# A change to a kernel

A Trainium2 kernel in raw Bass. Each change is traced through the code before it is run; then its result is given, and at the end why.

## The inputs

From the reference program:

~~~python
D_MODEL = 1024
BATCH = 1
SEQ = 512
DEPTH = 2
N_EVEN = (DEPTH + 1) // 2
N_ODD = DEPTH // 2
F32 = jnp.float32
NORM_EPS = 1e-6
D_FF = 2816
CONV_WIDTH = 4
LRU_WIDTH = D_MODEL // 2
LRU_BLOCKS = 8
LRU_BLOCK = LRU_WIDTH // LRU_BLOCKS
LRU_C = 8.0
RWKV_WIDTH = D_MODEL // 2
RWKV_HEADS = 8
RWKV_HEAD_DIM = RWKV_WIDTH // RWKV_HEADS
DECAY_RANK = 64
ICLR_RANK = 64
GATE_RANK = 128
RWKV_GN_EPS = 64e-5
SHIFT_WIDTH = 3 * RWKV_WIDTH + DECAY_RANK + ICLR_RANK + GATE_RANK
AB_IN = 2 * LRU_WIDTH + SHIFT_WIDTH
AB_MIX = LRU_WIDTH + RWKV_WIDTH
DN_HEADS = 8
DN_HEAD_DIM = 128
DN_WIDTH = DN_HEADS * DN_HEAD_DIM
DN_CHUNK = 64
C_IN = 4 * DN_WIDTH + 2 * DN_HEADS
kernel_name = 'hybrid_rglru_rwkv7_gdn_macaron'
~~~

The reference program's inputs, by name, type and shape:

~~~text
x: float32 [1, 512, 1024]
ffn_norm: float32 [2, 2, 1024]
ffn_w_gate: float32 [2, 2, 1024, 2816]
ffn_w_up: float32 [2, 2, 1024, 2816]
ffn_w_down: float32 [2, 2, 2816, 1024]
mix_norm: float32 [2, 1024]
final_norm: float32 [1024]
ab_w_in: float32 [1, 1024, 2816]
lru_conv_w: float32 [1, 4, 512]
lru_conv_b: float32 [1, 512]
lru_gate_a_w: float32 [1, 8, 64, 64]
lru_gate_a_b: float32 [1, 512]
lru_gate_x_w: float32 [1, 8, 64, 64]
lru_gate_x_b: float32 [1, 512]
lru_a_param: float32 [1, 512]
rwkv_mu: float32 [1, 1792]
rwkv_w0: float32 [1, 512]
rwkv_w2: float32 [1, 64, 512]
rwkv_a0: float32 [1, 512]
rwkv_a2: float32 [1, 64, 512]
rwkv_g2: float32 [1, 128, 512]
rwkv_k_k: float32 [1, 512]
rwkv_k_a: float32 [1, 512]
rwkv_r_k: float32 [1, 8, 64]
rwkv_ln_w: float32 [1, 512]
rwkv_ln_b: float32 [1, 512]
ab_w_out: float32 [1, 1024, 1024]
c_w_in: float32 [1, 1024, 4112]
dn_conv_w: float32 [1, 4, 3072]
dn_A_log: float32 [1, 8]
dn_dt_bias: float32 [1, 8]
dn_norm: float32 [1, 128]
c_w_out: float32 [1, 1024, 1024]
~~~

## The kernel

This version passes the check below. Parts that the changes do not touch are left out, as marked.

~~~python
from contextlib import ExitStack, contextmanager
import concourse.bass as bass
import numpy as np
from concourse import mybir
ALU = mybir.AluOpType
ACT = mybir.ActivationFunctionType
F32 = mybir.dt.float32
F32R = mybir.dt.float32r
P = 128
SEQ = 512
D_MODEL = 1024
D_FF = 2816
# ... lines 13 to 18 left out
C_ORDER = [b + h for p in range(4) for b in (8, 0, 16) for h in (2 * p, 2 * p + 1)] + list(range(24, 32))
CHUNK = 64
NCHUNK = SEQ // CHUNK
TT = SEQ // P
# ... lines 23 to 26 left out
EPS = 1e-6
# ... lines 28 to 39 left out
NPARAM = sum(n for _, n in PARAMS.values())
# ... lines 41 to 45 left out
    same = s // CHUNK == t // CHUNK
# ... lines 47 to 55 left out
        self.eng, self.sem, self.base, self.n = eng, sem, 0, 0
# ... lines 57 to 66 left out
        self.name, self.sem, self.base = name, sem, base
    def __call__(self, n):
        return self.sem, self.base + n
def layout(inputs):
# ... lines 71 to 73 left out
    def blocks(w):
        k, n = w.shape
        return np.ascontiguousarray(w.reshape(k // P, P, n // P, P).transpose(2, 1, 0, 3)).reshape(n // P, P, k)
# ... lines 77 to 106 left out
def hybrid_trunk_kernel(nc, x, params, const, w_gate, w_up, w_down, ab_in, ab_out, lru_a, lru_x,
                        rwkv_wa, rwkv_g, c_in, c_tail, c_out, out, plan=("ffn0", "ab", "ffn1", "ffn2", "c", "ffn3")):
    units, base = [], {}
    for phase in plan:
# ... lines 111 to 123 left out
    n_norms = len(plan) + 1
    norm_cols = []
    for phase in plan:
# ... lines 127 to 132 left out
    with ExitStack() as ctx:
# ... lines 134 to 136 left out
        def at(name, offset, shape, dtype=F32):
# ... lines 138 to 141 left out
        X_AT = 0
        H_AT = X_AT + KB * SEQ
# ... lines 144 to 146 left out
        TMP_AT = WS_AT + 2 * SPLIT * UNIT
        RSTD_AT = TMP_AT + 4 * SEQ
        ACC_AT = RSTD_AT + SEQ
        CONST_AT = ACC_AT + SEQ
        PARAM_AT = CONST_AT + NCONST
        X = at("X", X_AT, [P, KB, SEQ])
        H = at("H", H_AT, [P, 2, KB, SEQ], F32R)
        H_PARTS = (H[:, 0], H[:, 1])
        HF = at("HF", H_AT, [P, KB, SEQ])
# ... lines 156 to 159 left out
        US = at("US", TMP_AT + 2 * SEQ, [P, 2, SEQ])
        RSTD = at("RSTD", RSTD_AT, [P, SEQ])
        ACC = at("ACC", ACC_AT, [P, SEQ])
        CST = at("CST", CONST_AT, [P, NCONST])
        PRM = at("PRM", PARAM_AT, [P, NPARAM])
        def con(name):
            i = CONSTS.index(name) * P
            return CST[:, i:i + P]
        def half(name):
            i = len(CONSTS) * P + HALVES.index(name) * CHUNK
            return CST[:, i:i + CHUNK].unsqueeze(1).to_broadcast([P, NCHUNK, CHUNK])
        def par(name, i=0):
            c = PARAMS[name][0] + i
            return PRM[:, c:c + 1]
        BANK = [ctx.enter_context(nc.psum_tensor(f"bank{i}", [P, SEQ], F32)) for i in range(8)]
        GATE, UP, DOWN, SQ = BANK[0:2], BANK[2:4], BANK[4:6], BANK[6]
        def sem(name):
            return ctx.enter_context(nc.semaphore(name))
# ... lines 178 to 187 left out
        x_ready, sq_ready, acc_ready = pair_of("x_ready"), pair_of("sq_ready"), pair_of("acc_ready")
        hw_ready, hhi_ready, h_ready = pair_of("hw_ready"), pair_of("hhi_ready"), pair_of("h_ready")
        sum_ready, rms_ready, rstd_ready = sem("sum_ready"), sem("rms_ready"), sem("rstd_ready")
# ... lines 191 to 215 left out
        SH = at("SH", ACT_AT + 2 * Q, [P, NCHUNK, 4, CHUNK])
# ... lines 217 to 220 left out
        INV = [{k: at(f"{k}{b}", RAW_AT + (5 * b + n) * SEQ, [P, NCHUNK, CHUNK]) for n, k in enumerate(("TT", "TM", "XX", "XT", "IU"))}
               for b in range(2)]
        TKM = [at(f"TKM{b}", TMP_AT + b * SEQ, [P, NCHUNK, CHUNK]) for b in range(2)]
        MKM = [at(f"MKM{b}", TMP_AT + (2 + b) * SEQ, [P, NCHUNK, CHUNK]) for b in range(2)]
        TMPQ = quad("TMPQ", TMP_AT)
        PAD = at("PAD", TMP_AT, [P, 2, 516])
        DIFF = at("DIFF", TMP_AT + 2 * 516, [P, SEQ])
        SPARE_AT = (PARAM_AT + NPARAM + 7) // 8 * 8
        G2 = at("G2", SPARE_AT, [P, SEQ])
        SMALL = at("SMALL", SPARE_AT + SEQ, [P, 16, 4])
        PEND = at("PEND", SPARE_AT + SEQ + 64, [P, 4, NCHUNK])
        SDEC = at("SDEC", SPARE_AT + SEQ + 96, [P, 4, CHUNK])
        LRU_SCALE = SMALL[:, 15, :]
        LRU_NSCALE = SMALL[:, 14, :]
        z_read = sem("z_read")
        small_weights, pad_zero = sem("small_weights"), sem("pad_zero")
        sp_act, sp_vec = sem("sp_act"), sem("sp_vec")
        conv_ready, silu_done, gate_mm, gate_read = sem("conv_ready"), sem("silu_done"), sem("gate_mm"), sem("gate_read")
        lru_sq, lru_u2, lru_root, ya_ready, ya_hi, ya_lo, ya_kept = (sem("lru_sq"), sem("lru_u2"), sem("lru_root"),
# ... lines 240 to 257 left out
        def c_unit(name, k, n=TT):
# ... lines 259 to 265 left out
        for s in range(2):
            k = 20 + 10 * s
            CS.append({
                "DT": c_unit(f"c_DT{s}", k), "ATT": c_unit(f"c_ATT{s}", k + 1),
                "OTOK": c_unit(f"c_OTOK{s}", k + 1),
                "TT": c_unit(f"c_TT{s}", k + 2),
                "UW": at(f"c_UW{s}", ACT_AT + (k + 2) * UW_, [P, TT, 2 * P]),
                "NS": c_unit(f"c_NS{s}", (35, 34)[s], 3),
                "MT": c_unit(f"c_MT{s}", k + 6, 2),
                "RHS": at(f"c_RHS{s}", ACT_AT + (k + 7) * UW_, [P, TT, 2 * P]),
                "KDT": c_unit(f"c_KDT{s}", k + 9),
            })
        def both(name, k):
            return at(name, ACT_AT + k * UW_, [P, NCHUNK, CHUNK])
        C_TM, C_XT, C_IU, C_U21, C_TTH, C_XX = (both("c_TM", 23), both("c_XT", 33), both("c_IU", 26), both("c_U21", 26),
                                                both("c_TTH", 34), both("c_XX", 35))
        XTF_C = at("c_XTF", ACT_AT + 24 * UW_, [P, 2 * TT, P])
        KSQ = [at(f"KSQ{s}", ACT_AT + (40 + s) * UW_, [P, SEQ]) for s in range(2)]
        QSQ = [at(f"QSQ{s}", ACT_AT + (42 + s) * UW_, [P, SEQ]) for s in range(2)]
        OSQ = [at(f"OSQ{s}", ACT_AT + (20 + 10 * s) * UW_, [P, TT, P]) for s in range(2)]
# ... lines 286 to 288 left out
        TL = at("TL", SPARE_AT + 3 * P, [P, 20, TT, HEADS])
        SC = at("SC", SPARE_AT, [P, 10, 2, TT])
# ... lines 291 to 322 left out
        c_tm, c_xt1, c_x1, c_u_mm, c_iu, c_xx_mm, c_xx, c_xt, c_xt32_mm, c_xt32 = (again(k) for k in (
# ... lines 324 to 338 left out
        def flat(t):
            return t[:, :, :].rearrange("p a b -> p (a b)")
# ... lines 341 to 347 left out
        def _(sp):
# ... lines 349 to 352 left out
            sp.dma_start(PRM[:, :], params).then_inc(x_landed[0], 16)
            for i in range(KB // 2):
                sp.dma_start(X[:, 2 * i:2 * i + 2, :], x[:, 2 * i:2 * i + 2, :]).then_inc(x_landed[i], 16)
# ... lines 356 to 392 left out
            for m in range(KB):
                sp.wait_ge(out_ready, m + 1)
                sp.dma_start(out[m], HF[:, m, :]).then_inc(stored, 16)
            sp.wait_ge(stored, 16 * KB)
        @block.tensor
        def _(pe):
# ... lines 399 to 421 left out
            def norm_sum(n):
                if n == 0:
                    pe.wait_ge(landed, 16)
                pe.wait_ge(acc_ready[0], 4 * (n + 1))
                pe.wait_ge(acc_ready[1], 3 * (n + 1))
                pe.wait_ge(sq_ready[1], 4 * (n + 1))
                if n:
                    pe.wait_ge(rms_ready, n)
                pe.matmul(SQ[:, :], con("ones"), ACC[:, :], start=True, stop=False)
                pe.matmul(SQ[:, :], con("ones"), US[:, 1, :], start=False, stop=True).then_inc(sum_ready, 1)
# ... lines 432 to 483 left out
            for phase in plan:
# ... lines 485 to 499 left out
                if phase == "ab":
# ... lines 501 to 524 left out
                    for b in range(4):
                        pe.wait_ge(z_read, AB_BLOCKS)
                        pe.wait_ge(kk_sq, 4)
                        pe.matmul(BANK[(6, 7, 0, 1)[b]][:, :], con("ones_half"), KKSQ[:, b, :], start=True, stop=True).then_inc(norm_sum_mm, 1)
                    for b in range(4):
                        pe.wait_ge(low_read, 5 + b)
                        pe.wait_ge(bon_in, b + 1)
                        pe.matmul(BANK[2 + b][:, :], con("ones_half"), T2[:, b, :], start=True, stop=True).then_inc(bon_mm, 1)
# ... lines 533 to 617 left out
                    outputs(NCHUNK - 1, range(4))
                    pe.wait_ge(low_ready, 2)
                    for b in range(4):
                        pe.wait_ge(out_read, b + 1)
                        pe.matmul(BANK[b][:, :], con("ones_half"), YF[:, b, :], start=True, stop=True).then_inc(mean_mm, 1)
                    for b in range(4):
                        pe.wait_ge(out_sq_ready, b + 1)
                        pe.wait_ge(dev_ready, b + 1)
                        pe.matmul(BANK[4 + b][:, :], con("ones_half"), TMPQ[:, b, :], start=True, stop=True).then_inc(out_sq_mm, 1)
# ... lines 627 to 636 left out
                if phase == "c":
# ... lines 638 to 645 left out
                    def tail_products():
                        pe.wait_ge(*c_tail_lo(1))
                        pe.wait_ge(rms_ready, n + 1)
# ... lines 649 to 653 left out
                    def tail_token_major():
                        pe.wait_ge(*tf_ready(1))
                        for j in range(TT):
                            tr = pe.transpose(BANK[7][:, j * 16:(j + 1) * 16], TF[0:2 * HEADS, j * P:(j + 1) * P],
                                              con("ident")[0:2 * HEADS, 0:2 * HEADS])
                        tr.then_inc(c_tail_mm.sem, 1)
                    def decay_sums():
                        pe.wait_ge(*c_decay(1))
                        flat_g = TL[:, 3].rearrange("p t h -> p (t h)")
                        pe.matmul(BANK[7][:, 128:160], con("causal"), flat_g, start=True, stop=True)
                        pe.matmul(BANK[7][:, 192:224], con("ones"), flat_g, start=True, stop=True).then_inc(gcum_mm.sem, 1)
                    def banks(s):
                        return BANK[2 + 3 * s:5 + 3 * s]
                    def key_norms(p):
                        for s in range(2):
                            pe.wait_ge(*c_ksq(2 * p + s + 1))
                            for j in range(TT):
                                k = 4 * s + j
                                mm = pe.matmul(banks(1)[0][:, k:k + 1], KSQ[s][:, j * P:(j + 1) * P], con("ones")[:, 0:1],
                                               start=True, stop=True)
                            mm.then_inc(c_kn_mm.sem, 1)
                    def query_norms(p):
                        if p:
                            pe.wait_ge(*c_qw(2 * p - 1))
                        for s in range(2):
                            pe.wait_ge(*c_qsq(2 * p + s + 1))
                            for j in range(TT):
                                k = 4 * s + j
                                mm = pe.matmul(banks(0)[1][:, k:k + 1], QSQ[s][:, j * P:(j + 1) * P], con("ones")[:, 0:1],
                                               start=True, stop=True)
                            mm.then_inc(c_qn_mm.sem, 1)
                    lo, hi = slice(0, CHUNK), slice(CHUNK, P)
                    blocks = [(r, e, slice(e * CHUNK, (e + 1) * CHUNK)) for e in range(NCHUNK) for r in (lo, hi)]
                    def heads_back(p):
                        for s in range(2):
                            b0 = banks(s)[0]
                            pe.wait_ge(*c_otok(2 * p + s + 1))
                            for j in range(TT):
                                tr = pe.transpose(b0[:, j * P:(j + 1) * P], CS[s]["OTOK"][:, j, :], con("ident"))
                            tr.then_inc(c_ot_mm.sem, 1)
                    def core(p):
                        K, QQ, V = KQV[p % 2]
                        cols = [slice(j * P, (j + 1) * P) for j in range(TT)]
# ... lines 697 to 704 left out
                        for s in range(2):
# ... lines 706 to 709 left out
                            for j, c in enumerate(cols):
                                mm = pe.matmul(b2[:, c], GSUM[:, j, h:h + 1].to_broadcast([P, P]), con("ident"), start=True, stop=True)
# ... lines 712 to 714 left out
                        for s in range(2):
# ... lines 716 to 718 left out
                            for c in cols:
                                tr = pe.transpose(b2[:, c], K[s][:, c], con("ident"))
# ... lines 721 to 732 left out
                        def values_turned():
                            for s in range(2):
# ... lines 735 to 737 left out
                                for c in cols:
                                    tr = pe.transpose(b2[:, c], V[s][:, c], con("ident"))
                                tr.then_inc(c_vtr_mm.sem, 1)
                        u_bank, x_bank, t_bank = banks(0)[1], banks(1)[1], banks(0)[0]
                        for l in range(5):
                            pe.wait_ge(*c_tm(6 * p + l + 2))
                            if l == 0:
                                pe.wait_ge(*c_x1(p + 1))
                            else:
                                pe.wait_ge(*c_xx(5 * p + l))
                            for r, e, c in blocks:
                                mm = pe.matmul(u_bank[r, c], C_TM[r, e, :], C_XX[r, e, :], start=True, stop=True)
                            mm.then_inc(c_u_mm.sem, 1)
                            slot()
                            if l == 0 and p:
                                heads_back(p - 1)
                            if l == 1:
                                query_products()
                            if l == 2:
                                values_turned()
                            pe.wait_ge(*c_iu(5 * p + l + 1))
                            if l:
                                pe.wait_ge(*c_xt(4 * p + l))
                            for r, e, c in blocks:
                                mm = pe.matmul(x_bank[r, c], C_XT[r, e, :], C_IU[r, e, :], start=True, stop=True)
                            mm.then_inc(c_xx_mm.sem, 1)
                            if l == 4:
                                if p:
                                    pe.wait_ge(*c_o(2 * p))
                                for r, e, c in blocks:
                                    mm = pe.matmul(t_bank[r, c], C_IU[r, e, :], C_XT[r, e, :], start=True, stop=True)
                                mm.then_inc(c_xt32_mm.sem, 1)
                            slot()
                        pe.wait_ge(*c_xx(5 * p + 5))
                        for s in range(2):
                            for j in range(TT):
                                e = TT * s + j
                                mm = pe.matmul(u_bank[hi, e * CHUNK:(e + 1) * CHUNK], CS[s]["TT"][lo, j, hi], C_XX[lo, e, :],
                                               start=True, stop=True)
# ... lines 777 to 782 left out
                        for e in range(NCHUNK):
                            mm = pe.matmul(x_bank[lo, e * CHUNK:(e + 1) * CHUNK], C_U21[hi, e, :], XTF_C[hi, e, hi],
# ... lines 785 to 788 left out
                        for s in range(2):
# ... lines 790 to 794 left out
                            for j in range(TT):
                                mm = pe.matmul((b0, b1)[j // 2][:, j % 2 * 2 * P:(j % 2 + 1) * 2 * P], XTF_C[:, TT * s + j, :],
# ... lines 797 to 839 left out
                    for g in range(32):
                        slot()
                        if g == 3:
                            norm_sum(n)
# ... lines 844 to 862 left out
                             rows[-1] == KB - 1, ready=head_split if m < 2 else None, at_col=rows[0], done=rows[-1] == KB - 1)
                    for m in range(2):
                        mixed_rows(m, range(6))
                    heads_back(3)
                    for m in range(2):
                        mixed_rows(m, (6, 7))
                    for m in range(2, KB):
                        mixed_rows(m, range(KB))
            norm_sum(n_norms - 1)
        @block.scalar
        def _(act):
            def split_hi(c, i):
                cols = units[c][1]
                act.wait_ge(w_landed[c % RING], 16 * (c // RING + i + 1))
                if fits(c + 4 * i - SPLIT + 1):
                    act.wait_ge(unit_done, c + 4 * i - SPLIT + 1)
                act.activation(WS[:, 0, c % SPLIT, 0:cols], RAW[:, c % RING, 0:cols], ACT.Copy).then_inc(hi_ready, 1)
            def residual(n, i, j):
                act.wait_ge(x_ready[j], KB // 2 * n + i + 1)
                if j == 0 and fits(KB // 2 * n + i):
                    act.wait_ge(acc_ready[0], KB // 2 * n + i)
                if j == 1 and fits(3 * n + i):
                    act.wait_ge(acc_ready[1], 3 * n + i)
                    if n:
                        act.wait_ge(sum_ready, n)
                act.activation(US[:, j, :], X[:, 2 * i + j, :], ACT.Square).then_inc(sq_ready[j], 1)
                if n < n_norms - 1:
                    act.wait_ge(hw_ready[j], KB // 2 * n + i + 1)
                    act.activation(H[:, 0, 2 * i + j, :], GS[:, j, :], ACT.Copy).then_inc(hhi_ready[j], 1)
            def root(n):
                act.wait_ge(sum_ready, n + 1)
                if n:
                    last_use(act, plan[n - 1])
                act.activation(RSTD[:, :], SQ[:, :], ACT.Sqrt, bias=EPS, scale=1.0 / D_MODEL).then_inc(rms_ready, 1)
# ... lines 897 to 900 left out
            def ffn_hi(phase, i, j):
                q = ffn_index[phase] * (FB // 2) + i
                act.wait_ge(prod_ready[j], q + 1)
                act.activation(A[:, 0, 2 * i + j, :], US[:, j, :], ACT.Copy).then_inc(ahi_ready[j], 1)
# ... lines 905 to 920 left out
            for phase in plan:
                split_hi(base[phase] + 2, 0)
                root(norm_of[phase])
                if phase.startswith("ffn"):
# ... lines 925 to 951 left out
                        ffn_act(phase, i, j)
                        split_hi(up_last + 2 * j + 3, 0)
                        ffn_hi(phase, i, j)
                    with act.Fori(0, KB // 2 - 1) as i:
                        for j in range(2):
                            down(i, j)
                    for j in range(2):
                        down(KB // 2 - 1, j)
                if phase == "ab":
                    n, u0 = norm_of[phase], base[phase]
                    ap = PRM[:, PARAMS["lru_a_param"][0]:PARAMS["lru_a_param"][0] + 4]
                    step.link(act.activation(SMALL[:, 0, :], ap, ACT.Abs))
                    act.activation(SMALL[:, 1, :], SMALL[:, 0, :], ACT.Exp, scale=-1.0).then_inc(sp_act, 1)
                    act.wait_ge(sp_vec, 1)
                    act.activation(SMALL[:, 3, :], SMALL[:, 2, :], ACT.Ln).then_inc(sp_act, 1)
                    for t in range(AB_BLOCKS):
# ... lines 968 to 972 left out
                        if t in (9, 11):
                            k = (t - 9) // 2
                            for b in range(4):
                                act.wait_ge(gate_mm, 4 * k + b + 1)
                                act.activation((RG, IG)[k][:, b, :], BANK[2 + b][:, :], ACT.Sigmoid,
                                               bias=par(("lru_gate_a_b", "lru_gate_x_b")[k], b)).then_inc(gate_read, 1)
                        if t == 13:
                            act.wait_ge(gate_read, 4)
                            act.wait_ge(sp_vec, 2)
                            for b in range(4):
                                step.inc(act.activation(LA[:, b, :], RG[:, b, :], ACT.Exp, scale=LRU_NSCALE[:, b:b + 1]))
                            for b in range(4):
                                step.inc(act.activation(LU[:, b, :], RG[:, b, :], ACT.Tanh, scale=LRU_SCALE[:, b:b + 1]))
                            step.wait()
                            act.activation(RG[:, :, :], LA[:, :, :], ACT.Square).then_inc(lru_sq, 1)
                        if t == 15:
                            act.wait_ge(lru_u2, 1)
                            act.activation(LU[:, :, :], LU[:, :, :], ACT.Sqrt).then_inc(lru_root, 1)
# ... lines 991 to 994 left out
                    for b in range(4):
                        act.activation(KKSQ[:, b, :], KF[:, b, :], ACT.Square, scale=par("rwkv_k_k", b)).then_inc(kk_sq, 1)
                    for k in range(2):
                        for b in range(4):
                            act.wait_ge(small_mm, 4 * k + b + 1)
                            act.activation((SIG, AL)[k][:, b, :], BANK[2 + b][:, :], ACT.Sigmoid,
                                           bias=par(("rwkv_w0", "rwkv_a0")[k], b)).then_inc(low_read, 1)
                    act.wait_ge(norm_sum_mm, 4)
                    act.wait_ge(cum_ready, 1)
                    act.activation(PINV[:, :, :], CUM[:, :, :], ACT.Exp, scale=DECAY_C).then_inc(exp_ready, 1)
                    act.wait_ge(exp_ready, 1)
                    act.wait_ge(cum_ready, 2)
                    act.activation(CUM[:, :, :], CUM[:, :, :], ACT.Exp, scale=-DECAY_C).then_inc(exp_ready, 1)
                    act.activation(CPRE[:, :, :], CPRE[:, :, :], ACT.Exp, scale=-DECAY_C).then_inc(exp_ready, 1)
                    act.wait_ge(ss_max, 4)
                    step.link(act.activation(TMPQ[:, :, :], TMPQ[:, :, :], ACT.Ln, scale=float(2.0 ** 20)))
                    act.activation(TMPQ[:, :, :], TMPQ[:, :, :], ACT.Exp, scale=-0.5,
                                   bias=float(10 * np.log(2.0))).then_inc(inv_norm_ready, 1)
# ... lines 1013 to 1017 left out
                    for k, dst in enumerate((VT, KT, BT)):
                        for j in range(TT):
# ... lines 1020 to 1044 left out
                    act.activation(TMPQ[:, :, :], TMPQ[:, :, :], ACT.Exp, scale=-0.5).then_inc(decay_ready, 1)
# ... lines 1046 to 1048 left out
                if phase == "c":
# ... lines 1050 to 1053 left out
                    def piece():
# ... lines 1055 to 1058 left out
                        if k == 1 and 0 <= t < 24:
# ... lines 1060 to 1063 left out
                            act.activation(c_place(t)[:, :], PAD[:, t % 2, 3:3 + SEQ], ACT.Copy,
                                           scale=par("dn_conv_w", 72 + C_ORDER[t])).then_inc(c_tap.sem, 1)
                        u = t - 1
                        if k == 2 and 0 <= u < C_BLOCKS:
# ... lines 1068 to 1070 left out
                            act.activation(TANH[:, :], c_place(u)[:, :] if u < 24 else c_place(u), ACT.Tanh,
                                           scale=0.5).then_inc(c_tanh.sem, 1)
# ... lines 1073 to 1087 left out
                    lo, hi = slice(0, CHUNK), slice(CHUNK, P)
                    def roots(p):
# ... lines 1090 to 1096 left out
                        if p < 4:
                            act.activation(SQK, LNK, ACT.Exp, scale=0.5, bias=float(np.log(0.5))).then_inc(c_sqk.sem, 1)
                        if p:
                            act.activation(RN, RN, ACT.Exp, scale=-0.5).then_inc(c_rn.sem, 1)
                    def heads_back(p):
                        for s in range(2):
                            act.wait_ge(*c_ot_mm(2 * p + s + 1))
                            act.activation(O[:, 2 * p + s, :], banks(s)[0][:, :], ACT.Copy, scale=par("dn_norm")).then_inc(c_o.sem, 1)
                    def banks(s):
                        return BANK[2 + 3 * s:5 + 3 * s]
                    def core(p):
# ... lines 1108 to 1115 left out
                        for s in range(2):
                            act.wait_ge(*c_tt(2 * p + s + 1))
                            for r in (lo, hi):
                                act.activation(C_TTH[r, TT * s:TT * (s + 1), :], CS[s]["TT"][r, :, r], ACT.Copy).then_inc(c_tth.sem, 1)
# ... lines 1120 to 1127 left out
                        u_bank, x_bank, t_bank = banks(0)[1], banks(1)[1], banks(0)[0]
                        for l in range(5):
# ... lines 1130 to 1135 left out
                            act.activation(C_XX[:, :, :], halves(x_bank[:, :]), ACT.Copy).then_inc(c_xx.sem, 1)
                            if l == 0 and p:
                                heads_back(p - 1)
                            if l == 4:
                                act.wait_ge(*c_xt32_mm(p + 1))
                                act.wait_ge(*c_xtf_zero(1))
                                for r in (hi, lo):
                                    act.activation(XTF_C[r, :, r], halves(t_bank[r, :]), ACT.Copy).then_inc(c_xt32.sem, 1)
                            piece()
                        act.wait_ge(*c_u21_mm(p + 1))
                        act.activation(C_U21[hi, :, :], halves(u_bank[hi, :]), ACT.Copy, scale=-1.0).then_inc(c_u21.sem, 1)
                        piece()
                        act.wait_ge(*c_xt64_mm(p + 1))
                        act.activation(XTF_C[lo, :, hi], halves(x_bank[lo, :]), ACT.Copy).then_inc(c_xt64.sem, 1)
                        piece()
                        for s in range(2):
                            b0, b1, b2 = banks(s)
                            for k in range(2):
                                act.wait_ge(*c_solve_mm(4 * p + 2 * s + k + 1))
                                for j in (2 * k, 2 * k + 1):
                                    ins = act.activation(CS[s]["UW"][:, j, :], (b0, b1)[k][:, j % 2 * 2 * P:(j % 2 + 1) * 2 * P],
                                                         ACT.Copy, scale=BR2[p % 2][:, s, j:j + 1])
# ... lines 1158 to 1169 left out
                        for s in range(2):
                            b0, b1, b2 = banks(s)
                            act.wait_ge(*c_out_mm(2 * p + s + 1))
                            for j in range(TT):
# ... lines 1174 to 1179 left out
                    for g in range(32):
                        piece()
                        if g == 18:
                            act.wait_ge(*tail_scaled(2))
                            step.link(act.activation(TL[:, 5], TL[:, 4], ACT.Abs))
                            act.activation(TL[:, 6], TL[:, 5], ACT.Exp, scale=-1.0).then_inc(al_act.sem, 1)
                            al = PARAMS["dn_A_log"][0]
                            act.activation(TL[:, 9, 0, :], PRM[:, al:al + HEADS], ACT.Exp).then_inc(al_act.sem, 1)
# ... lines 1188 to 1202 left out
                if phase in ("ab", "c"):
                    c0 = base[phase] + (AB_BLOCKS if phase == "ab" else C_BLOCKS)
                    act.wait_ge(mixer_done[phase], 1)
                    for m in range(KB):
                        if c0 + m + 2 < n_units:
                            split_hi(c0 + m + 2, 0)
                        residual(norm_of[phase] + 1, m // 2, m % 2)
            root(n_norms - 1)
        @block.gpsimd
        def _(pool):
            def residual(n, i, j):
                pool.wait_ge(sq_ready[j], KB // 2 * n + i + 1)
                if j == 0 and fits(3 * n + i):
                    pool.wait_ge(acc_ready[1], 3 * n + i)
                if j == 1:
                    pool.wait_ge(acc_ready[0], KB // 2 * n + i + 1)
                pool.tensor_tensor(ACC[:, :], ACC[:, :], US[:, j, :], ALU.add).then_inc(acc_ready[j], 1)
            def clear(n):
                if n:
                    pool.wait_ge(sum_ready, n)
                pool.memset(ACC[:, :], 0.0).then_inc(acc_clear, 1)
# ... lines 1224 to 1232 left out
            def pool_inverse(q):
                for z in range(2):
# ... lines 1235 to 1239 left out
                    step.link(pool.tensor_tensor(w["TM"][:, :, :], w["TT"][:, :, :], half("pair1"), ALU.mult))
                    pool.tensor_tensor(w["XT"][:, :, :], half("ident"), w["TM"][:, :, :],
                                       ALU.subtract).then_inc(xt1_ready[z], 1)
                for l in range(5):
                    for z in range(2):
# ... lines 1245 to 1249 left out
                        pool.tensor_tensor(w["TM"][:, :, :], w["TT"][:, :, :], half(f"pair{2 << l}"),
# ... lines 1251 to 1253 left out
            for phase in plan:
# ... lines 1255 to 1257 left out
                if phase == "c":
                    pool.wait_ge(unit_done, base[phase])
                    pool.memset(XTF_C[:, :, :], 0.0).then_inc(c_xtf_zero.sem, 1)
                    for p in range(HEADS // 2):
                        def pairs(m):
                            pool.tensor_tensor(C_TM[:, :, :], C_TTH[:, :, :], half(f"pair{m}"), ALU.mult).then_inc(c_tm.sem, 1)
# ... lines 1264 to 1290 left out
        def _(vec):
# ... lines 1292 to 1301 left out
            def residual_add(n, i, j, bank, factor, done):
                vec.wait_ge(unit_done, done)
                vec.scalar_tensor_tensor(X[:, 2 * i + j, :], bank[:, :], factor, X[:, 2 * i + j, :],
                                         ALU.mult, ALU.add).then_inc(x_ready[j], 1)
# ... lines 1306 to 1317 left out
            def inverse_root(n):
                vec.wait_ge(rms_ready, n + 1)
                vec.reciprocal(RSTD[:, :], RSTD[:, :]).then_inc(rstd_ready, 1)
# ... lines 1321 to 1327 left out
            def product(phase, i, j):
# ... lines 1329 to 1331 left out
                vec.tensor_tensor(US[:, j, :], GS[:, j, :], US[:, j, :], ALU.mult).then_inc(prod_ready[j], 1)
# ... lines 1333 to 1361 left out
            for phase in plan:
                split_lo(base[phase] + 2, 0)
                inverse_root(norm_of[phase])
                vec.wait_ge(rstd_ready, norm_of[phase] + 1)
# ... lines 1366 to 1396 left out
                if phase == "ab":
# ... lines 1398 to 1401 left out
                    vec.wait_ge(sum_ready, n + 1)
# ... lines 1403 to 1421 left out
                    for t in range(AB_BLOCKS):
# ... lines 1423 to 1428 left out
                        vec.tensor_tensor(z, BANK[t % 2][:, :], RSTD[:, :], ALU.mult).then_inc(z_read, 1)
# ... lines 1430 to 1442 left out
                        if t >= 8:
# ... lines 1444 to 1449 left out
                            vec.scalar_tensor_tensor(dst, DIFF[:, :], par("rwkv_mu", mu), z,
                                                     ALU.mult, ALU.add).then_inc(p_ready, 1)
                            vec.wait_ge(p_ready, t - 7)
                        if t == 14:
                            vec.wait_ge(lru_sq, 1)
                            vec.scalar_tensor_tensor(flat(LU), flat(RG), 1.0, flat(LU), ALU.add, ALU.mult).then_inc(lru_u2, 1)
# ... lines 1456 to 1544 left out
                    for c in range(NCHUNK):
                        if c:
                            g = GT[:, :, c * CHUNK:(c + 1) * CHUNK]
                            vec.wait_ge(predict_mm, c)
                            vec.tensor_tensor(g, g, BANK[0][:, 0:4 * CHUNK].rearrange("p (b v) -> p b v", v=CHUNK),
                                              ALU.add).then_inc(predict_added, 1)
                        if c < NCHUNK - 1:
# ... lines 1552 to 1557 left out
                            vec.tensor_tensor(SH[:, c + 1, :, :], SDEC[:, :, :],
                                              BANK[3][:, 0:4 * CHUNK].rearrange("p (b v) -> p b v", v=CHUNK),
                                              ALU.add).then_inc(state_ready, 1)
                            vec.wait_ge(state_ready, c + 1)
                    for b in range(4):
                        vec.wait_ge(out_mm, b + 1)
                        vec.tensor_tensor(YF[:, b, :], BANK[4 + b][:, :], YI[:, b, :], ALU.add).then_inc(out_read, 1)
                    for b in range(4):
                        vec.wait_ge(mean_mm, b + 1)
                        vec.wait_ge(out_read, b + 1)
                        vec.scalar_tensor_tensor(DF[:, b, :], BANK[b][:, :], -1.0 / CHUNK, YF[:, b, :],
                                                 ALU.mult, ALU.add).then_inc(dev_ready, 1)
# ... lines 1570 to 1578 left out
                    for b in range(4):
# ... lines 1580 to 1582 left out
                        vec.scalar_tensor_tensor(YF[:, b, :], DF[:, b, :], par("rwkv_ln_b", b), BANK[b][:, :],
                                                 ALU.add, ALU.mult).then_inc(mixed_ready, 1)
# ... lines 1585 to 1590 left out
                if phase == "c":
                    n, u0 = norm_of[phase], base[phase]
                    vec.wait_ge(h_ready[1], KB // 2 * (n + 1))
                    vec.wait_ge(sum_ready, n + 1)
# ... lines 1595 to 1598 left out
                    def tail():
# ... lines 1600 to 1605 left out
                        vec.tensor_tensor(TL[:, 4], TL[:, 11], PRM[:, db:db + HEADS].unsqueeze(1).to_broadcast([P, TT, HEADS]),
                                          ALU.add).then_inc(tail_scaled.sem, 1)
# ... lines 1608 to 1620 left out
                        step.link(vec.tensor_tensor(TL[:, 15], TL[:, 15], TL[:, 16], ALU.add))
                        vec.wait_ge(*al_act(2))
                        vec.scalar_tensor_tensor(TL[:, 3], TL[:, 15], -1.0, TL[:, 9, 0:1, :].to_broadcast([P, TT, HEADS]),
# ... lines 1624 to 1632 left out
                    def piece():
# ... lines 1634 to 1637 left out
                        if k == 0 and 0 <= t < C_BLOCKS:
                            vec.wait_ge(unit_done, u0 + t + 1)
                            vec.tensor_tensor(pad[:, 3:3 + SEQ] if t < 24 else GATE_C[:, t % 4, :], BANK[t % 2][:, :], RSTD[:, :],
# ... lines 1641 to 1645 left out
                        if k == 2 and dst is not None:
                            vec.wait_ge(*c_z(t + 1))
                            vec.wait_ge(*c_tap(t + 1))
                            for r in (2, 1):
                                step.wait()
                                step.inc(vec.scalar_tensor_tensor(dst[:, :], pad[:, r:r + SEQ], par("dn_conv_w", 24 * r + C_ORDER[t]),
                                                                  dst[:, :], ALU.mult, ALU.add))
                        if k == 2 and 0 <= t - 26 < 6:
                            gate(t - 26)
                        if k == 3 and dst is not None:
                            step.wait()
                            vec.scalar_tensor_tensor(dst[:, :], pad[:, 0:SEQ], par("dn_conv_w", C_ORDER[t]), dst[:, :],
                                                     ALU.mult, ALU.add).then_inc(c_conv.sem, 1)
                        u = t - 1
                        if k == 3 and 0 <= u < C_BLOCKS:
                            x_ = KQV[u // 6 % 2][u % 6 // 2][u % 2][:, :] if u < 24 else GATE_C[:, u % 4, :]
                            vec.wait_ge(*c_tanh(u + 1))
                            vec.scalar_tensor_tensor(x_, TANH[:, :], 1.0, x_, ALU.add, ALU.mult).then_inc(c_silu.sem, 1)
                    def banks(s):
                        return BANK[2 + 3 * s:5 + 3 * s]
                    def key_norms(p):
# ... lines 1667 to 1669 left out
                        step.link(vec.tensor_scalar(KSS, heads_of(banks(1)[0]), 4 * EPS, None, ALU.add))
                        step.link(vec.reciprocal(BR2[p % 2], KSS))
# ... lines 1672 to 1674 left out
                    def heads_of(bank):
                        return bank[:, 0:2 * TT].rearrange("p (s t) -> p s t", s=2)
                    def query_norms(p):
                        vec.wait_ge(*c_qn_mm(2 * p + 2))
                        vec.tensor_scalar(QN[p % 2], heads_of(banks(0)[1]), 4 * EPS, P * EPS, ALU.add, ALU.mult).then_inc(c_qn.sem, 1)
                    def out_sums(p):
# ... lines 1681 to 1684 left out
                        vec.wait_ge(*c_qn(p + 1))
                        vec.scalar_tensor_tensor(OV, OSS, 1.0 / P, QN[p % 2], ALU.mult, ALU.add).then_inc(c_ov.sem, 1)
                    def heads_scaled(p):
                        vec.wait_ge(*c_rn(p + 1))
                        for s in range(2):
                            vec.tensor_tensor(CS[s]["OTOK"][:, :, :], quarters(banks(s)[0][:, :]), token_cols(RN[:, s, :]),
                                              ALU.mult).then_inc(c_otok.sem, 1)
                    def turn(dst, src):
                        return vec.transpose(flat(dst), flat(src))
                    def core(p):
                        K, QQ, V = KQV[p % 2]
                        cols = [slice(j * P, (j + 1) * P) for j in range(TT)]
                        if p:
                            out_sums(p - 1)
                        piece()
                        for s in range(2):
# ... lines 1701 to 1703 left out
                            for j, c in enumerate(cols):
                                ins = vec.scalar_tensor_tensor(CS[s]["DT"][:, j, :], b2[:, c], GSUM[:, j, h:h + 1], con("future"),
# ... lines 1706 to 1708 left out
                        for s in range(2):
# ... lines 1710 to 1712 left out
                            for j, c in enumerate(cols):
                                ins = vec.scalar_tensor_tensor(CS[s]["TT"][:, j, :], b1[:, c], BR2[p % 2][:, s, j:j + 1],
# ... lines 1715 to 1719 left out
                        vec.tensor_tensor(C_XT[:, :, :], half("ident"), C_TM[:, :, :], ALU.subtract).then_inc(c_xt1.sem, 1)
                        vec.wait_ge(*c_xt1(p + 1))
                        turn(C_XX, C_XT).then_inc(c_x1.sem, 1)
# ... lines 1723 to 1738 left out
                        u_bank = banks(0)[1]
                        for l in range(5):
                            vec.wait_ge(*c_u_mm(5 * p + l + 1))
                            vec.tensor_tensor(C_IU[:, :, :], half("ident"), halves(u_bank[:, :]), ALU.subtract).then_inc(c_iu.sem, 1)
                            if l == 1:
                                query_decays()
                            piece()
                            if l < 4:
                                vec.wait_ge(*c_xx(5 * p + l + 1))
                                turn(C_XT, C_XX).then_inc(c_xt.sem, 1)
                            if l in (3, 4):
                                query_scaled(l - 3)
                            piece()
                        if p < 3:
                            key_norms(p + 1)
                        piece()
                        piece()
                        piece()
                        piece()
                        for s in range(2):
# ... lines 1759 to 1761 left out
                            for k in range(2):
                                ins = vec.scalar_tensor_tensor(CS[s]["MT"][:, k, :], con("ident"), CD[:, k + 1, h:h + 1], b2[:, cols[k]],
# ... lines 1764 to 1769 left out
                        for k in range(2):
                            for s in range(2):
# ... lines 1772 to 1774 left out
                                vec.tensor_tensor(CS[s]["NS"][:, k + 1, :], CS[s]["NS"][:, k + 1, :], b2[:, cols[2 + k]],
                                                  ALU.add).then_inc(c_state.sem, 1)
# ... lines 1777 to 1780 left out
                    for g in range(32):
                        piece()
                        if g == 9:
                            vec.wait_ge(*c_tail_mm(1))
                            vec.tensor_tensor(TF[0:2 * HEADS, :], BANK[6][0:2 * HEADS, :], RSTD[0:2 * HEADS, :],
# ... lines 1786 to 1788 left out
                        if g == 29:
                            vec.wait_ge(*gcum_mm(1))
                            vec.tensor_copy(GSUM, BANK[7][:, 128:160].rearrange("p (t h) -> p t h", t=TT)).then_inc(gtok_ready.sem, 1)
                            vec.tensor_copy(TL[:, 19], BANK[7][:, 192:224].rearrange("p (t h) -> p t h", t=TT)).then_inc(gtok_ready.sem, 1)
# ... lines 1793 to 1812 left out
                if phase in ("ab", "c"):
                    c0 = base[phase] + (AB_BLOCKS if phase == "ab" else C_BLOCKS)
                    for m in range(KB):
                        residual_add(norm_of[phase] + 1, m // 2, m % 2, BANK[m] if phase == "c" and m < 2 else DOWN[m % 2], 1.0, c0 + m + 1)
                        if c0 + m + 2 < n_units:
                            split_lo(c0 + m + 2, 0)
                        if norm_of[phase] + 1 < n_norms - 1:
                            residual_split(norm_of[phase] + 1, m // 2, m % 2)
            n = n_norms - 1
            inverse_root(n)
            vec.wait_ge(rstd_ready, n + 1)
            for m in range(KB):
                w = norm_cols[n] + m
                vec.scalar_tensor_tensor(HF[:, m, :], X[:, m, :], PRM[:, w:w + 1], RSTD[:, :],
                                         ALU.mult, ALU.mult).then_inc(out_ready, 1)
def kernel(**inputs):
    import numpy as _np
    import concourse.bacc as _bacc
    from concourse import mybir as _mybir
    from concourse.bass_utils import run_bass_kernel_spmd as _run
    arrays = layout(inputs)
    nc = _bacc.Bacc("TRN2", target_bir_lowering=False, num_devices=1)
# ... lines 1835 to 1840 left out
    return _np.ascontiguousarray(got.reshape(D_MODEL, SEQ).transpose(1, 0)).reshape(1, SEQ, D_MODEL)
~~~

## The check

Each version is built for the chip and then run in the instruction-level simulator with its race detector on. The run must end, and the outputs must be finite and agree with the reference within bounds. A version can fail by a data race, a semaphore race, a deadlock, NaN or inf, wrong values, a read of memory that it has not written, or a refusal by the build. The simulator fills memory that was never written with NaN and refuses most reads of bytes that still belong to an earlier tile. The race detector takes semaphore waits and drains, with what follows from them, as order. Queue order serves between TensorE's matmuls and transposes, except in the row-tile case below; on another engine it does not order a compute instruction's write after an earlier compute instruction's read, whatever the distance. It also counts as data races, when nothing orders them, two engines on one PSUM bank and 32-partition quadrant, reads included; two matmuls from different row tiles of one tiling mode into one bank and quadrant; and two Pool instructions in which different Q7 cores both read or both write the same 16 partitions, the cores being counted from each operand's start partition. A wait on an engine's compute instruction covers its earlier compute instructions. Most reads of SBUF or PSUM bytes last written under another tensor's name are refused, padding included.

## Change 1, to the kernel above

~~~diff
--- before.py
+++ after.py
@@ -683,7 +683,9 @@
                                                start=True, stop=True)
                             mm.then_inc(c_qn_mm.sem, 1)
                     lo, hi = slice(0, CHUNK), slice(CHUNK, P)
-                    blocks = [(r, e, slice(e * CHUNK, (e + 1) * CHUNK)) for e in range(NCHUNK) for r in (lo, hi)]
+                    def blocks(crossed):
+                        return [(r, (hi if r is lo else lo) if crossed and e >= TT else r, e, slice(e * CHUNK, (e + 1) * CHUNK))
+                                for k in range(TT) for e in (k, TT + k) for r in (lo, hi)]
                     def heads_back(p):
                         for s in range(2):
                             b0 = banks(s)[0]
@@ -745,8 +747,8 @@
                                 pe.wait_ge(*c_x1(p + 1))
                             else:
                                 pe.wait_ge(*c_xx(5 * p + l))
-                            for r, e, c in blocks:
-                                mm = pe.matmul(u_bank[r, c], C_TM[r, e, :], C_XX[r, e, :], start=True, stop=True)
+                            for r, f, e, c in blocks(l > 0):
+                                mm = pe.matmul(u_bank[f, c], C_TM[r, e, :], C_XX[r, e, :], start=True, stop=True)
                             mm.then_inc(c_u_mm.sem, 1)
                             slot()
                             if l == 0 and p:
@@ -758,14 +760,14 @@
                             pe.wait_ge(*c_iu(5 * p + l + 1))
                             if l:
                                 pe.wait_ge(*c_xt(4 * p + l))
-                            for r, e, c in blocks:
-                                mm = pe.matmul(x_bank[r, c], C_XT[r, e, :], C_IU[r, e, :], start=True, stop=True)
+                            for r, f, e, c in blocks(l > 0):
+                                mm = pe.matmul(x_bank[r, c], C_XT[f, e, :], C_IU[f, e, :], start=True, stop=True)
                             mm.then_inc(c_xx_mm.sem, 1)
                             if l == 4:
                                 if p:
                                     pe.wait_ge(*c_o(2 * p))
-                                for r, e, c in blocks:
-                                    mm = pe.matmul(t_bank[r, c], C_IU[r, e, :], C_XT[r, e, :], start=True, stop=True)
+                                for r, f, e, c in blocks(True):
+                                    mm = pe.matmul(t_bank[r, c], C_IU[f, e, :], C_XT[f, e, :], start=True, stop=True)
                                 mm.then_inc(c_xt32_mm.sem, 1)
                             slot()
                         pe.wait_ge(*c_xx(5 * p + 5))
@@ -1689,6 +1691,12 @@
                         for s in range(2):
                             vec.tensor_tensor(CS[s]["OTOK"][:, :, :], quarters(banks(s)[0][:, :]), token_cols(RN[:, s, :]),
                                               ALU.mult).then_inc(c_otok.sem, 1)
+                    def turn_crossed():
+                        h = TT * CHUNK
+                        lo, hi = slice(0, CHUNK), slice(CHUNK, P)
+                        vec.transpose(flat(C_XT)[:, 0:h], flat(C_XX)[:, 0:h])
+                        vec.transpose(flat(C_XT)[hi, h:2 * h], flat(C_XX)[lo, h:2 * h])
+                        vec.transpose(flat(C_XT)[lo, h:2 * h], flat(C_XX)[hi, h:2 * h]).then_inc(c_xt.sem, 1)
                     def turn(dst, src):
                         return vec.transpose(flat(dst), flat(src))
                     def core(p):
@@ -1745,7 +1753,7 @@
                             piece()
                             if l < 4:
                                 vec.wait_ge(*c_xx(5 * p + l + 1))
-                                turn(C_XT, C_XX).then_inc(c_xt.sem, 1)
+                                turn_crossed()
                             if l in (3, 4):
                                 query_scaled(l - 3)
                             piece()
~~~

### Trace

1. The hunks in the diff's order.
- Hunk 1: the list `blocks` becomes `blocks(crossed)`, yielding (r, f, e, c). For e >= 4, when crossed, f is the other partition half. The order becomes e = 0, 4, 1, 5, 2, 6, 3, 7.
- Hunk 2: the U product writes `u_bank[f, c]` from `C_TM[r, e]` and `C_XX[r, e]`, crossed for l > 0. `u_bank = banks(0)[1]` is BANK[3].
- Hunk 3: the X product writes `x_bank[r, c]` (`banks(1)[1]`, BANK[6]) from `C_XT[f, e]` and `C_IU[f, e]`. At l == 4 the product into `t_bank` (BANK[2]) reads half f and writes half r.
- Hunk 4: new `turn_crossed`, three VectorE transposes of C_XX into C_XT, incrementing `c_xt` on the last.
- Hunk 5: `turn(C_XT, C_XX)` becomes `turn_crossed()` for l < 4.

2. Enumeration of the new list. CHUNK is 64, NCHUNK is 8, TT is 4. The loops `for k in range(TT) for e in (k, TT + k) for r in (lo, hi)` give 4·2·2 = 16 entries, as before: 8 values of e times two halves. Uncrossed, f = r everywhere, so l = 0 makes the old set of products in another order. Crossed, k = 0 gives (lo, lo, 0), (hi, hi, 0), (lo, hi, 4), (hi, lo, 4). The last trip, k = 3, gives (lo, lo, 3), (hi, hi, 3), (lo, hi, 7), (hi, lo, 7). Each (output half, e) pair appears once for f and once for r, so the bank is covered completely with no column written twice.

3. Are the values still right? At l = 0 C_XT comes from `half("ident")` minus C_TM, uncrossed, and blocks(False) reads it uncrossed. After `c_xx`, `turn_crossed` puts the transposes of C_XX[lo, e >= 4] in C_XT[hi] and those of C_XX[hi] in C_XT[lo]. At l = 1, for e = 4, U of half lo lands in `u_bank[hi]`. The subtraction from the full `half("ident")` keeps it in C_IU[hi]. The X product for r = lo reads `C_XT[hi, 4]` and `C_IU[hi, 4]`, both belonging to logical half lo, and writes `x_bank[lo]`. That matches, and C_XX keeps its uncrossed layout. At l = 4, `t_bank[r]` uses C_IU[f] and C_XT[f], with C_XT last turned at l = 3, so XTF_C receives uncrossed halves. The identity half is used for both partition halves by the existing full subtraction; its constant data are not printed. The values agree in intent.

4. Does the VectorE transpose across halves work? The Trainium skill (VectorE page) says that the VectorE transpose handles 32×32 blocks only. Every slice here is 64 partitions by 256 columns, or 128 by 256 for the first, all multiples of 32. Through l = 3, the pair levels 1, 2, 4, 8, 16 grow the inverse to diagonal blocks of 32, so a per-block transpose is the full transpose, as with the old `turn`. Each instruction has one input, so no pair of SBUF inputs starts in different quadrants. The names `lo` and `hi` are local to `turn_crossed`; `flat` yields [P, 512], and h = 256. The three destinations are disjoint and together cover C_XT.

5. Are the three transposes ordered with their neighbours? Only the last increments `c_xt`, by one. The PE's `pe.wait_ge(*c_xt(4 * p + l))` counts four per p (l = 0..3), which still holds. A wait on an engine's compute instruction covers its earlier compute instructions, so all three are covered. The write of C_XT follows `vec.wait_ge(*c_xx(5 * p + l + 1))`. ACT issues that increment after reading `x_bank`; the ACT wait lines are left out, but data must have come from the X product, whose completion ends the reads of C_XT. C_XX is read by the transposes and written next only after the next X product, which waits for `c_xt`. Closed on the printed waits, apart from the unseen ACT wait.

6. Operand legality for the matmuls. Stationary and moving operands share a half in each call: (r, r) in U, (f, f) in X and T. K is 64 and M is 64. A row half feeding the other output half already occurs in `u_bank[hi, ...]` from `CS[s]["TT"][lo, j, hi]`; the tile position follows from the operand start and output start partitions. Nothing to refuse is visible.

7. Which row tiles write which bank and quadrant? The row tile is set by where the operands start and the column tile by where the output starts. Before the change, `u_bank[r, c]` from half r meant that partitions 0 to 63 of BANK[3] got only row tile 0, and 64 to 127 only row tile 64. After it, at l = 1, k = 0:
- matmul 1: row tile 0 into BANK[3] partitions 0–63, columns 0–63;
- matmul 2: row tile 64 into partitions 64–127, columns 0–63;
- matmul 3: row tile 0 into partitions 64–127, columns 256–319;
- matmul 4: row tile 64 into partitions 0–63, columns 256–319.
Matmuls 1 and 4 are from different row tiles into the same bank and quadrants 0 and 1. Matmuls 2 and 3 do the same for quadrants 2 and 3, and are adjacent in issue.

8. Does anything order them? The loop body is one `pe.matmul` with no wait, and the sole increment, `mm.then_inc(c_u_mm.sem, 1)`, comes after all 16. The preceding waits on `c_tm` and `c_xx` precede matmul 1. Queue order would serve if the row tile were the same, but the check excepts row tiles. The Trainium skill (PSUM page) says that two TensorE writes from different row tiles of one tiling mode into one bank and quadrant raise the collision error, with disjoint columns no excuse because the guard is by bank and quadrant, and software must synchronise them. Both are 64×64 tiles, so the tiling mode is one. The output width of 64 fp32 columns is over the 4 at which the error was measured. The suspicion becomes a failure.

9. The remaining products. In X at l = 1, `x_bank[lo, 0]` is fed from row half lo and `x_bank[lo, 4]` from row half hi: the same fault in BANK[6]. In T at l = 4, `t_bank` repeats it in BANK[2]. The older cross-half writes, such as `u_bank[hi, ...]` from TT[lo], come after `pe.wait_ge(*c_xx(5 * p + 5))`, a chain that passes through completion of the earlier U matmuls, since C_IU is formed after `c_u_mm`. Those are ordered; the new ones are not.

10. Weighing. Values, counts, transposes and operand starts hold. The unsynchronised pair in step 7 is present on every schedule from l = 1 of p = 0, before any output exists. The forecast is a data race in the form of a PSUM bank conflict between row tiles in BANK[3], followed by the same in BANK[6] and BANK[2].

Verdict before the run: it fails with a data race (chance of passing: 4 in 100).

### Result

The version failed with a data race.

~~~text
PsumBankConflict: PSUM bank conflict (core 0): PE WRITE(bank3) and the earlier PE WRITE(bank3) both use PSUM bank 3, partitions 64-95, and nothing orders them: the earlier instruction is PE instruction #7430 and engine PE is only synchronized with PE instructions through #7422. PSUM collision: two Tensor Engine matmuls from different row tiles (stationary operands at SBUF partitions 64 and 0, tiling mode 64x64) write the same PSUM bank quadrant (partitions 64-127 and 64-127) without ordering. The PE array runs different row tiles of one tiling mode concurrently; on trn2 this is NRT error 1004 (PSUM_COLLISION) at 4 or more fp32 columns per matmul and silently wrong sums at 1-2 columns.
Prior Instruction I-5387 :  PE Matmult out=[dt.float32@bank3_set+32768:[[512, 64], [1, 64]]] in=[dt.float32@c_XX_155_set+32768:[[512, 64], [1, 64]], dt.float32@c_TM_150_set+32768:[[512, 64], [1, 64]]] start_tensor_calc=True stop_tensor_calc=True tile_size=(64, 64) tile_position=(64, 64) 
Current Instruction I-5388 :  PE Matmult out=[dt.float32@bank3_set+33024:[[512, 64], [1, 64]]] in=[dt.float32@c_XX_155_set+256:[[512, 64], [1, 64]], dt.float32@c_TM_150_set+256:[[512, 64], [1, 64]]] start_tensor_calc=True stop_tensor_calc=True tile_size=(64, 64) tile_position=(0, 64) 
~~~

## Trying a fix

Steps 7 and 8 found this fault. Matmults I-5387 at tile (64, 64) and I-5388 at tile (0, 64) are matmuls 2 and 3 there, in bank 3; PE is synchronized only through #7422, short of #7430. Banks 6 and 2 need the same order; free banks are not evident from the printed lines.

~~~diff
--- before.py
+++ after.py
@@ -234,4 +234,5 @@
         LRU_NSCALE = SMALL[:, 14, :]
         z_read = sem("z_read")
+        cross_mm = sem("cross_mm")
         small_weights, pad_zero = sem("small_weights"), sem("pad_zero")
         sp_act, sp_vec = sem("sp_act"), sem("sp_vec")
@@ -686,5 +687,10 @@
                     def blocks(crossed):
                         return [(r, (hi if r is lo else lo) if crossed and e >= TT else r, e, slice(e * CHUNK, (e + 1) * CHUNK))
-                                for k in range(TT) for e in (k, TT + k) for r in (lo, hi)]
+                                for e in range(NCHUNK) for r in (lo, hi)]
+                    crossings = [0]
+                    def cross(mm):
+                        crossings[0] += 1
+                        mm.then_inc(cross_mm, 1)
+                        pe.wait_ge(cross_mm, crossings[0])
                     def heads_back(p):
                         for s in range(2):
@@ -749,4 +755,6 @@
                                 pe.wait_ge(*c_xx(5 * p + l))
                             for r, f, e, c in blocks(l > 0):
+                                if l and e == TT and r is lo:
+                                    cross(mm)
                                 mm = pe.matmul(u_bank[f, c], C_TM[r, e, :], C_XX[r, e, :], start=True, stop=True)
                             mm.then_inc(c_u_mm.sem, 1)
@@ -762,4 +770,6 @@
                                 pe.wait_ge(*c_xt(4 * p + l))
                             for r, f, e, c in blocks(l > 0):
+                                if l and e == TT and r is lo:
+                                    cross(mm)
                                 mm = pe.matmul(x_bank[r, c], C_XT[f, e, :], C_IU[f, e, :], start=True, stop=True)
                             mm.then_inc(c_xx_mm.sem, 1)
@@ -768,4 +778,6 @@
                                     pe.wait_ge(*c_o(2 * p))
                                 for r, f, e, c in blocks(True):
+                                    if e == TT and r is lo:
+                                        cross(mm)
                                     mm = pe.matmul(t_bank[r, c], C_IU[f, e, :], C_XT[f, e, :], start=True, stop=True)
                                 mm.then_inc(c_xt32_mm.sem, 1)
~~~

Each crossed list now issues eight straight products, waits for the last, then issues eight crossed ones. Within either group a quadrant has one row tile, and the wait separates the groups in banks 3, 6 and 2. The nine increments per pair are counted in issue order and touch no older count. The new risk is one more semaphore against an unprinted total, or a fault in the crossed transposes that the race hid; both seem less likely than a pass. Chance of passing: 84 in 100.

The patched version passed the check.

The pass bears out step 7's conflict and, with the crossed layout kept, gives outputs within bounds; it was not run on a chip. The patch cures the fault: a self-wait on `cross_mm` parts the two groups. It gives up the interleaving of `e = k` and `TT + k`, and with it any overlap between straight and crossed products. The waits for BANK[6] and BANK[2] were not tested alone. The added semaphore fitted.

## Why change 1 failed

The deciding rule comes from the check and the Trainium skill's PSUM page: row tiles of one tiling mode may not write one bank and quadrant unordered, even in disjoint columns. Before the change, row half and output half were both `r` in these loops, so each quadrant had one row tile per list. A chip would be harmed: each matmul covers 64 fp32 columns, and both the message and the page put error 1004 at 4 or more.

The trace in hindsight. The forecast was right, by the reported cause. Steps 7 and 8 decided it, and they hold. Step 5 rested on a left-out ACT wait, and step 3 on constant data not printed for `half("ident")`. The conflicts that step 9 names in BANK[6] and BANK[2] were not reported before the run stopped; the patched version orders all three products, so no run shows them separately. The failing run did not test the layout reasoning of steps 3 and 4 to an output. The patched version did: it keeps `turn_crossed` and the crossed operands, and its outputs agree with the reference within bounds.

To carry over. When a change sends matmul results from one partition half to the other, list for each PSUM bank and quadrant the operand start partitions of the writers that no wait on completion separates. Two different row tiles of one tiling mode there, with no drain between them either, conflict even in disjoint columns. If both are wanted, give each row tile its own bank, or put a wait on the completion of the first group before the second.
